# A change to a kernel

A Trainium2 kernel in raw Bass. Each change is traced through the code before it is run; then its result is given, and at the end why.

## The inputs

From the reference program:

~~~python
D_MODEL = 1024
BATCH = 1
SEQ = 1024
DEPTH = 1
DEC_BATCH = 8
DEC_SEQ = 16
PAST_LEN = 512
CHUNK = 64
Q_BLOCK = 128
EPS = 1e-6
D_FF = 2816
MLA_HEADS = 8
Q_LORA = 384
KV_LORA = 256
NOPE_DIM = 64
ROPE_DIM = 32
MLA_V_DIM = 64
ROPE_THETA = 10000.0
FOX_HEADS = 8
FOX_HEAD_DIM = 64
FOX_W = FOX_HEADS * FOX_HEAD_DIM
MIX_W = MLA_HEADS * MLA_V_DIM + FOX_W
IN_COLS = Q_LORA + KV_LORA + ROPE_DIM + 3 * FOX_W + FOX_HEADS
kernel_name = "mla_fox_macaron_streaming_step"
_drawn_inputs = setup_inputs
def setup_inputs(seed: int = 0) -> dict:
    key = jax.random.key(seed)
    ks = jax.random.split(key, 32)
    f32 = jnp.float32
    def nrm(k, shape, scale=1.0):
        return jax.random.normal(k, shape, f32) * scale
    def gain(k, n):
        return 1.0 + 0.02 * jax.random.normal(k, (DEPTH, n), f32)
    return {
        "x_prompt": nrm(ks[0], (BATCH, SEQ, D_MODEL)),
        "x_sample": nrm(ks[1], (DEC_BATCH, DEC_SEQ, D_MODEL)),
        "cache_mla_ckv": nrm(ks[2], (DEPTH, DEC_BATCH, PAST_LEN, KV_LORA)),
        "cache_mla_krope": nrm(ks[3], (DEPTH, DEC_BATCH, PAST_LEN, ROPE_DIM)),
        "cache_fox_k": nrm(ks[4], (DEPTH, DEC_BATCH, PAST_LEN, FOX_HEADS, FOX_HEAD_DIM)),
        "cache_fox_v": nrm(ks[5], (DEPTH, DEC_BATCH, PAST_LEN, FOX_HEADS, FOX_HEAD_DIM)),
        "cache_fox_logf": jax.nn.log_sigmoid(3.0 + nrm(ks[6], (DEPTH, DEC_BATCH, PAST_LEN, FOX_HEADS))),
        "g_ffn1_pre": gain(ks[7], D_MODEL),
        "g_ffn1_post": gain(ks[8], D_MODEL),
        "w_ffn1_gu": nrm(ks[9], (DEPTH, D_MODEL, 2 * D_FF), D_MODEL ** -0.5),
        "w_ffn1_down": nrm(ks[10], (DEPTH, D_FF, D_MODEL), D_FF ** -0.5),
        "g_mix_pre": gain(ks[11], D_MODEL),
        "g_mix_post": gain(ks[12], D_MODEL),
        "w_in": nrm(ks[13], (DEPTH, D_MODEL, IN_COLS), D_MODEL ** -0.5),
        "b_forget": 3.0 + 0.1 * nrm(ks[14], (DEPTH, FOX_HEADS)),
        "g_q_latent": gain(ks[15], Q_LORA),
        "w_q_up": nrm(ks[16], (DEPTH, Q_LORA, MLA_HEADS * (NOPE_DIM + ROPE_DIM)), Q_LORA ** -0.5),
        "g_kv_latent": gain(ks[17], KV_LORA),
        "w_kv_up": nrm(ks[18], (DEPTH, KV_LORA, MLA_HEADS * (NOPE_DIM + MLA_V_DIM)), KV_LORA ** -0.5),
        "w_out": nrm(ks[19], (DEPTH, MIX_W, D_MODEL), MIX_W ** -0.5),
        "g_ffn2_pre": gain(ks[20], D_MODEL),
        "g_ffn2_post": gain(ks[21], D_MODEL),
        "w_ffn2_gu": nrm(ks[22], (DEPTH, D_MODEL, 2 * D_FF), D_MODEL ** -0.5),
        "w_ffn2_down": nrm(ks[23], (DEPTH, D_FF, D_MODEL), D_FF ** -0.5),
    }
def setup_inputs(seed=0):
    import zlib
    import numpy as np
    out = dict(_drawn_inputs(seed))
    spreads = {}
    factors = {'g_ffn1_pre': 3.283,
     'g_ffn1_post': 4.945,
     'g_mix_post': 11.92,
     'g_q_latent': 8.0,
     'g_kv_latent': 3.02,
     'g_ffn2_pre': 21.505,
     'g_ffn2_post': 34.792,
     'cache_fox_logf': 4.089}
    for name, (base, spread) in spreads.items():
        noise = np.random.default_rng([zlib.crc32(name.encode()), seed]).standard_normal(out[name].shape)
        drawn = base * np.exp(spread * noise) if base else spread * noise
        out[name] = __import__('jax').numpy.asarray(drawn.astype(out[name].dtype))
    for name, factor in factors.items():
        out[name] = (out[name] * factor).astype(out[name].dtype)
    return out
~~~

## The kernel

This version passes the check below. Parts that the changes do not touch are left out, as marked.

~~~python
import numpy as np
import concourse.bass as bass
from concourse import mybir
from contextlib import ExitStack
F32, F32R, BF16 = mybir.dt.float32, mybir.dt.float32r, mybir.dt.bfloat16
ACT, ALU, AX = mybir.ActivationFunctionType, mybir.AluOpType, mybir.AxisListType
P = 128
D = 1024
KD = D // P
SEQ, DECB, DECT, PAST = 1024, 8, 16, 512
T = SEQ + DECB * DECT
TT = T // P
PT = SEQ // P
TG, GN = 3, T // 3
FF = 2816
FC = FF // P
FB = 2
NB = FC // FB
EPS = 1e-6
HALF = 512
class Tools:
# ... lines 22 to 25 left out
    def __exit__(self, *e):
        if self.sems and e[0] is None:
# ... lines 28 to 38 left out
        self.sems.append(self.ctx.enter_context(self.nc.semaphore(f"{self.tag}_{name}")))
        return self.sems[-1]
    def block(self):
        return self.nc.Block()
def plain(ap):
    return ap.bitcast(F32)
def split_product(pe, out, w_hi, w_lo, x_hi, x_lo, first, last):
    pe.matmul(out, w_hi, x_hi, start=first, stop=False)
    pe.matmul(out, w_hi, x_lo, start=False, stop=False)
    return pe.matmul(out, w_lo, x_hi, start=False, stop=last)
class Region:
    def __init__(self, nc, tag, start, size):
        self.nc, self.tag, self.at, self.end = nc, tag, start, start + size
    def take(self, name, shape, dt=F32):
        size = int(np.prod(shape[1:])) * 4
        assert self.at + size <= self.end
        part = self.nc.alloc_sbuf_tensor_at(f"{self.tag}_{name}", shape, dt, offset=self.at)
        self.at += size
        return part
class Boundary:
# ... lines 59 to 66 stand in the diff
        self.ssq, self.mean, self.root, self.rstd = [stats[:, n, :, :] for n in range(4)]
        self.gain_in = [k.sem(f"{name}_gain_in{m}") for m in range(2)]
        if pre is None:
            self.resid, self.normed_rows = self.resid + self.normed_rows, None
        self.ring = len(self.resid)
        self.resid_in = [k.sem(f"{name}_resid_in{m}") for m in range(self.ring)]
        self.squared, self.mean_ok, self.root_ok, self.rstd_ok, self.normed = [
            [k.sem(f"{name}_{n}_{m}") for m in ("post", "pre")] for n in ("squared", "mean_ok", "root_ok", "rstd_ok", "normed")]
        self.by_dve = 0 if pre is not None else 2
        self.summed, self.stored, self.flipped, self.hi_ok, self.lo_ok = [k.sem(f"{name}_{n}") for n in ("summed", "stored", "flipped", "hi_ok", "lo_ok")]
    def stages(self, s):
        return [(m, t) for m, t, on in ((0, s, self.post), (1, s - self.lag, self.pre)) if on and 0 <= t < TT]
    def load_first(self, sp):
        if self.post:
            sp.dma_start(self.gain[0], self.post[0].partition_broadcast(P)).then_inc(self.gain_in[0], 16)
            for t in range(self.ring):
                sp.dma_start(self.resid[t], self.post[2](t)).then_inc(self.resid_in[t], 16)
        if self.pre is not None:
            sp.dma_start(self.gain[1], self.pre.partition_broadcast(P)).then_inc(self.gain_in[1], 16)
    def load_and_store(self, sp, end=TT, start=0):
        for t in range(start, end):
            sp.wait_ge(self.summed, t + 1)
            sp.dma_start(self.post[3](t), self.acc[:, t, :]).then_inc(self.stored, 16)
            if t + self.ring < TT:
                sp.dma_start(self.resid[t % self.ring], self.post[2](t + self.ring)).then_inc(self.resid_in[t % self.ring], 16)
        if end == TT:
            sp.wait_ge(self.stored, 16 * TT)
    def act(self, act, s):
        for m, t in self.stages(s):
            if m == 1 and self.post:
                act.wait_ge(self.summed, t + 1)
            else:
                self.acc_ready(act, t)
            if t:
                act.wait_ge(self.squared[m], t)
            act.activation(self.junk[m], self.acc[:, t, :], ACT.Square, accum_out=self.ssq[:, m, t:t + 1]).then_inc(self.squared[m], 1)
# ... lines 103 to 110 stand in the diff
                               ACT.Copy).then_inc(self.hi_ok, 1)
    def dve(self, dve, s):
        for m, t in self.stages(s):
# ... lines 114 to 126 stand in the diff
        for m, t in self.stages(s):
            if t == 0:
                dve.wait_ge(self.gain_in[m], 16)
            if m and t >= 2:
                dve.wait_ge(self.flipped, 2 * (t - 2) + 2)
# ... lines 132 to 140 stand in the diff
        if t == TT - self.by_dve:
            eng.wait_ge(self.summed, t)
        eng.tensor_tensor(self.acc[:, t, :], self.acc[:, t, :], self.resid[t % self.ring], ALU.add).then_inc(self.summed, 1)
    def pool(self, pool, t):
        if t < TT - self.by_dve:
            self.add(pool, t)
    def pe(self, pe, t):
        pe.wait_ge(self.normed[1], t + 1)
        for h in range(2):
            if t >= 2:
                pe.wait_ge(self.lo_ok, 2 * (t - 2) + h + 1)
            for c in range(4):
                kk = 4 * h + c
                last = pe.transpose(self.flips[(2 * t + h) % 4][:, c * P:c * P + P], self.normed_rows[t % 2][:, kk * P:kk * P + P], self.ident[:, :])
            last.then_inc(self.flipped, 1)
def gate_up_source(w_gu):
    return w_gu.rearrange("(k p) (s f n) -> p k s f n", p=P, s=2, n=P)
def load_gate_up(sp, raw, w_gu, at, loaded):
    for s in range(2):
        sp.dma_start(raw[:, :, s * P:s * P + P], gate_up_source(w_gu)[:, :, s, at, :].rearrange("p k f n -> p (k f) n")).then_inc(loaded, 16)
def feed_forward(nc, tag, ident, acc, xT_hi, xT_lo, w_gu, w_down, gu_raw, gu_in, rows_of, entry_pre, exit_post, exit_pre, load_next):
    with Tools(nc, tag) as k:
# ... lines 163 to 166 left out
        def borrowed(*names):
            return [Region(nc, tag, starts[name], 2 * D * 4) for name in names]
        for j in range(FB):
            buffer(f"gu_raw{j}", [P, KD, 2 * P])
        gu_hi = [buffer(f"gu_hi{j}", [P, KD, 2 * P], F32R) for j in range(FB)]
        gu_lo = [buffer(f"gu_lo{j}", [P, KD, 2 * P], F32R) for j in range(FB)]
        dn_raw = buffer("dn_raw", [P, FB, D])
        dn_hi = buffer("dn_hi", [P, FB, D], F32R)
        dn_lo = buffer("dn_lo", [P, FB, D], F32R)
        a_hi = buffer("a_hi", [P, FB, T], F32R)
        a_lo = buffer("a_lo", [P, FB, T], F32R)
        silu = k.sb("silu", [P, 2, GN])
        prod = k.sb("prod", [P, 2, GN])
        gate_ps = k.ps("gate_ps", [P, 2, HALF])
        up_ps = k.ps("up_ps", [P, 2, HALF])
        DR = 3
        down_ps = k.ps("down_ps", [P, DR + 1, HALF])
        dn_in = k.sem("dn_in")
        hi_ok = k.sem("hi_ok")
        W = FB + 1
        lo_ok = k.sem("lo_ok")
        GU = FB * TG
        gu_ready = k.sem("gu_ready")
        silu_ok = k.sem("silu_ok")
        prod_ok = k.sem("prod_ok")
        a_hi_ok = k.sem("a_hi_ok")
        a_lo_ok = k.sem("a_lo_ok")
        DU = TT * 2
        down_ready = k.sem("down_ready")
        added = k.sem("added")
        bit_hi, bit_lo = k.sem("bit_hi"), k.sem("bit_lo")
# ... lines 198 to 210 stand in the diff
                         [gate_ps[:, 0, :], gate_ps[:, 1, :], up_ps[:, 0, :], up_ps[:, 1, :]])
        with k.block() as block:
            @block.sync
            def _(sp):
                def gate_up(i, ahead, j):
                    sp.wait_ge(lo_ok, i * W + (ahead * W + j + 1))
                    load_gate_up(sp, gu_raw[j], w_gu, bass.ds(i * FB + (ahead * FB + j), 1), gu_in[j])
                def down(i, ahead):
                    sp.wait_ge(lo_ok, i * W + (ahead * W + W))
                    sp.dma_start(dn_raw[:, :, :], dn_src[:, bass.ds(i * FB + ahead * FB, FB), :]).then_inc(dn_in, 16)
                if rows_of:
                    for t in range(TT):
# ... lines 223 to 230 stand in the diff
                        gate_up(i, 1, j)
                    down(i, 1)
                sp.wait_ge(gu_ready, LAST * GU + (2 * GU))
                leave.load_first(sp)
                load_next(sp)
                leave.load_and_store(sp)
            @block.gpsimd
            def _(pool):
                def gate_up(i, ahead, j):
                    pool.wait_ge(hi_ok, i * W + (ahead * W + j + 1))
                    pool.tensor_tensor(gu_lo[j][:, :, :], gu_raw[j][:, :, :], plain(gu_hi[j][:, :, :]), ALU.subtract).then_inc(lo_ok, 1)
                def down(i):
                    pool.wait_ge(hi_ok, i * W + W)
                    pool.tensor_tensor(dn_lo[:, :, :], dn_raw[:, :, :], plain(dn_hi[:, :, :]), ALU.subtract).then_inc(lo_ok, 1)
                pool.sem_inc(lo_ok, W)
                if not rows_of:
                    pool.wait_ge(lo_ok, W + 1)
                for j in range(0 if rows_of else 1, FB):
                    gate_up(0, 0, j)
                with pool.Fori(0, LAST) as i:
                    down(i)
                    for j in range(FB):
                        gate_up(i, 1, j)
                down(LAST)
                for s in range(TT):
# ... lines 256 to 287 stand in the diff
                units(LAST)
                for s in range(leave.steps):
# ... lines 290 to 304 stand in the diff
                        dst = acc[:, t, h * HALF:h * HALF + HALF]
                        dve.wait_ge(down_ready, i * DU + (1 + m + 1))
                        if first:
                            dve.tensor_copy(dst, down_ps[:, m % DR, :]).then_inc(added, 1)
                        else:
                            dve.tensor_tensor(dst, down_ps[:, m % DR, :], dst, ALU.add).then_inc(added, 1)
                dve.sem_inc(prod_ok, 2)
# ... lines 312 to 321 stand in the diff
                    units(i)
                    for t in range(TT):
                        down(i, t)
                units(LAST)
                for s in range(leave.steps + 1):
                    if s < TT:
                        down(LAST, s)
                    if s:
# ... lines 330 to 337 stand in the diff
                    pe.wait_ge(prod_ok, i * GU + (u + 1))
                    toks = slice(g * GN, g * GN + GN)
                    for s, bank in enumerate((gate_ps, up_ps)):
                        for kk in range(KD):
                            if bits and s == 0:
                                pe.wait_ge(bit_lo, kk + 1) if kk < KD - 1 else pe.wait_ge(lo_ok, W + 1)
                            last = split_product(pe, bank[:, u % 2, 0:GN], gu_hi[j][:, kk, s * P:s * P + P], gu_lo[j][:, kk, s * P:s * P + P],
                                                 xT_hi[:, kk, toks], xT_lo[:, kk, toks], kk == 0, kk == KD - 1)
# ... lines 346 to 355 stand in the diff
                        for j in range(FB):
# ... lines 357 to 378 stand in the diff
                        down(i, t)
                block_products(LAST)
                AFTER = 4
                for t in range(TT + AFTER):
                    if t < TT:
                        down(LAST, t)
                    if leave.pre is not None and t >= AFTER:
                        leave.pe(pe, t - AFTER)
QL, KVL, ROPE, NOPE, VD = 384, 256, 32, 64, 64
H = 8
FW = H * 64
QW = NOPE + ROPE
IN_COLS = QL + KVL + ROPE + 3 * FW + H
FOX_AT = QL + KVL + ROPE
GATE_AT = IN_COLS - H
QC, KC = QL // P, KVL // P
KH = KD // 2
def load_in_group(sp, raw, w_in, columns, loaded):
    src = w_in.rearrange("(k p) n -> p k n", p=P)
# ... lines 398 to 402 left out
def input_projection(nc, tag, w_in, raw, raw_at, first_in, xT_hi, xT_lo, fox_rows, cq, ckv, gate):
    cols = [[(FOX_AT + n * FW, FW)] for n in range(3)] + [[(0, QL), (GATE_AT, H)], [(QL, KVL + ROPE)]]
    width = [sum(w for _, w in c) for c in cols]
    NG = len(cols)
    R = 3
    with Tools(nc, tag) as k:
# ... lines 409 to 414 left out
        prod = k.ps("prod", [P, R, HALF])
        w_at = [first_in] + [[k.sem(f"w_at{n}{h}") for h in range(2)] for n in range(1, NG)]
        hi_ok = k.sem("hi_ok")
        lo_ok = k.sem("lo_ok")
# ... lines 419 to 422 left out
        with k.block() as block:
            @block.sync
            def _(sp):
                for n in range(NG):
                    if n + 1 < NG:
                        sp.wait_ge(lo_ok, KD * n + KD)
                        load_in_group(sp, raw, w_in, cols[n + 1], w_at[n + 1])
# ... lines 430 to 436 left out
            def _(act):
                for n in range(NG):
                    for c in range(KD):
                        h, kk = divmod(c, KH)
                        if kk == 0:
                            act.wait_ge(w_at[n][h], 16 * len(cols[n]))
                        if n:
                            act.wait_ge(piece_used, (n - 1) * (KD - 1) + c + 1) if c < KD - 1 else act.wait_ge(tile_ok, n * TT)
                        act.activation(hi[h][:, kk, 0:width[n]], raw[h][:, kk, 0:width[n]], ACT.Copy).then_inc(hi_ok, 1)
            @block.vector
            def _(dve):
                def split_low(n):
                    for c in range(KD):
                        h, kk = divmod(c, KH)
                        dve.wait_ge(hi_ok, n * KD + c + 1)
                        dve.tensor_tensor(lo[h][:, kk, 0:width[n]], raw[h][:, kk, 0:width[n]], plain(hi[h][:, kk, 0:width[n]]), ALU.subtract).then_inc(lo_ok, 1)
                dve.sem_inc(taken, R)
                split_low(0)
                for n in range(NG):
                    for t in range(TT):
                        if t == TT - 1 and n + 1 < NG:
                            split_low(n + 1)
                        dve.wait_ge(tile_ok, n * TT + t + 1)
                        if n < 3:
                            if n or t >= R:
                                dve.wait_ge(stored[t % R], 16 * (n * TT // R + t // R))
                            dve.tensor_copy(stage[:, t % R, :], prod[:, t % R, :]).then_inc(taken, 1)
                        elif n == 3:
                            dve.tensor_copy(gate[:, t, :], prod[:, t % R, QL:QL + H])
                            dve.tensor_copy(cq[:, t, :], prod[:, t % R, 0:QL]).then_inc(taken, 1)
                        else:
                            dve.tensor_copy(ckv[:, t, :], prod[:, t % R, 0:KVL + ROPE]).then_inc(taken, 1)
            @block.tensor
            def _(pe):
                def group(n, w):
                    for t in range(TT):
                        pe.wait_ge(taken, n * TT + (t + 1))
                        for c in range(KD):
                            h, kk = divmod(c, KH)
                            if t == 0:
                                pe.wait_ge(lo_ok, n * KD + (c + 1))
                            last = split_product(pe, prod[:, t % R, 0:w], xT_hi[:, c, t * P:t * P + P], xT_lo[:, c, t * P:t * P + P],
# ... lines 479 to 482 left out
                with pe.Fori(0, 3) as n:
# ... lines 484 to 486 left out
def latents(nc, tag, ident, cq, ckv, gate, g_q, g_kv, b_forget, w_q_up, w_kv_up, cos_sin, q_rows, kv_rows, region, krope, logf, ckv_out, krope_out, logf_out):
    R = 3
    HQ = H * QW // 2
    with Tools(nc, tag) as k:
# ... lines 491 to 496 left out
        q_raw, kv_raw = k.sb("q_raw", [P, QC, H * QW]), k.sb("kv_raw", [P, KC, D])
        q_hi, q_lo = k.sb("q_hi", [P, QC, H * QW], F32R), k.sb("q_lo", [P, QC, H * QW], F32R)
        kv_hi, kv_lo = k.sb("kv_hi", [P, KC, D], F32R), k.sb("kv_lo", [P, KC, D], F32R)
        cqT_hi, cqT_lo = region.take("cqT_hi", [P, R, QC, P], F32R), region.take("cqT_lo", [P, R, QC, P], F32R)
        junk = region.take("junk", [P, QL + KVL])
        ckvT_hi, ckvT_lo = k.sb("ckvT_hi", [P, R, KC, P], F32R), k.sb("ckvT_lo", [P, R, KC, P], F32R)
        flip = k.ps("flip", [P, 4, HALF])
        prod = k.ps("prod", [P, 4, HALF])
        w_at = [k.sem(f"w_at{n}") for n in range(2)]
        consts_in, w_hi, w_q_lo, w_kv_lo, squared, mean_ok, root_ok, rstd_ok, normed, flipped, hi_ok, lo_ok, made, taken, rotated, roped = [
            k.sem(n) for n in ("consts_in", "w_hi", "w_q_lo", "w_kv_lo", "squared", "mean_ok", "root_ok", "rstd_ok", "normed", "flipped", "hi_ok", "lo_ok",
# ... lines 508 to 514 left out
        with k.block() as block:
            @block.sync
            def _(sp):
# ... lines 518 to 527 left out
                sp.wait_ge(normed, 2 * TT)
# ... lines 529 to 531 left out
            def _(pool):
                pool.wait_ge(w_hi, 1)
                pool.tensor_tensor(q_lo[:, :, :], q_raw[:, :, :], plain(q_hi[:, :, :]), ALU.subtract).then_inc(w_q_lo, 1)
            @block.scalar
            def _(act):
                def evacuate(t):
                    for h in range(2):
                        n = made_by(t - 1) + h
                        act.wait_ge(made, n + 1)
                        act.activation(q_rows[:, t, h * HQ:h * HQ + HQ], prod[:, n % 4, 0:HQ], ACT.Copy).then_inc(taken, 1)
                    for h in range(2 if t < PT else 0):
                        n = made_by(t - 1) + 2 + h
                        act.wait_ge(made, n + 1)
                        act.activation(kv_rows[:, t, h * HALF:h * HALF + HALF], prod[:, n % 4, :], ACT.Copy).then_inc(taken, 1)
                def split_high(t):
                    for m, (_, _, hi, _, pieces) in enumerate(both):
# ... lines 548 to 550 left out
                        act.activation(hi[:, t % R, :, :], flip[:, (2 * t + m) % 4, 0:pieces * P].rearrange("p (k n) -> p k n", n=P), ACT.Copy).then_inc(hi_ok, 1)
                for t in range(TT + 2):
                    if t < TT:
                        if t:
                            act.wait_ge(squared, 2 * t)
                        for m, (rows, w, _, _, _) in enumerate(both):
                            act.activation(junk[:, m * QL:m * QL + w], rows[:, t, 0:w], ACT.Square, accum_out=ssq[:, t, m:m + 1]).then_inc(squared, 1)
                        act.wait_ge(mean_ok, 2 * t + 2)
                        act.activation(root[:, t, :], mean[:, t, :], ACT.Sqrt).then_inc(root_ok, 1)
                    for n, (raw, hi) in enumerate(((q_raw, q_hi), (kv_raw, kv_hi))):
                        if t == n:
                            act.wait_ge(w_at[n], 16)
                            act.activation(hi[:, :, :], raw[:, :, :], ACT.Copy).then_inc(w_hi, 1)
# ... lines 564 to 575 left out
            def _(dve):
                def split_low(t):
                    for m, (_, _, hi, lo, pieces) in enumerate(both):
                        dve.wait_ge(hi_ok, 2 * t + m + 1)
                        dve.tensor_tensor(lo[:, t % R, :, :], flip[:, (2 * t + m) % 4, 0:pieces * P].rearrange("p (k n) -> p k n", n=P),
                                          plain(hi[:, t % R, :, :]), ALU.subtract).then_inc(lo_ok, 1)
                def rope(t):
# ... lines 583 to 589 left out
                    for n, (x, y) in enumerate(((q1, c), (q2, s), (q1, s), (q2, c))):
                        last = dve.tensor_tensor(rot[:, n, :, :], x, y, ALU.mult)
                    last.then_inc(rotated, 1)
                    dve.wait_ge(rotated, t + 1)
                    dve.tensor_tensor(q1, rot[:, 0, :, :], rot[:, 1, :, :], ALU.subtract).then_inc(roped, 1)
                    dve.tensor_tensor(q2, rot[:, 2, :, :], rot[:, 3, :, :], ALU.add).then_inc(roped, 1)
                for t in range(TT + 2):
                    if t < TT:
                        dve.wait_ge(squared, 2 * t + 2)
                        for m, (_, w, _, _, _) in enumerate(both):
                            dve.tensor_scalar(mean[:, t, m:m + 1], ssq[:, t, m:m + 1], 1.0 / w, EPS, ALU.mult, ALU.add).then_inc(mean_ok, 1)
# ... lines 601 to 605 left out
                        for m, (rows, w, _, _, _) in enumerate(both):
                            gain = (gq_bc, gkv_bc)[m]
                            dve.scalar_tensor_tensor(rows[:, t, 0:w], rows[:, t, 0:w], rstd[:, t, m:m + 1], gain[:, :], ALU.mult, ALU.mult).then_inc(normed, 1)
                    if t == 1:
                        dve.wait_ge(w_hi, 2)
                        dve.tensor_tensor(kv_lo[:, :, :], kv_raw[:, :, :], plain(kv_hi[:, :, :]), ALU.subtract).then_inc(w_kv_lo, 1)
                    if 0 <= t - 1 < TT:
                        split_low(t - 1)
                    if t == 2:
                        c, s = cs[:, :, 0, :], cs[:, :, 1, :]
                        dve.tensor_tensor(rot_k[:, :, 0, :], x1, c, ALU.mult)
                        dve.tensor_tensor(rot_k[:, :, 1, :], x2, s, ALU.mult)
                        dve.tensor_tensor(rot_k[:, :, 2, :], x1, s, ALU.mult)
                        dve.tensor_tensor(rot_k[:, :, 3, :], x2, c, ALU.mult).then_inc(key_rotated, 1)
                        dve.wait_ge(key_rotated, 1)
                        dve.tensor_tensor(krope[:, :, 0:ROPE // 2], rot_k[:, :, 0, :], rot_k[:, :, 1, :], ALU.subtract).then_inc(key_roped, 1)
                        dve.tensor_tensor(krope[:, :, ROPE // 2:ROPE], rot_k[:, :, 2, :], rot_k[:, :, 3, :], ALU.add).then_inc(key_roped, 1)
                        dve.tensor_tensor(z[:, :, :], gate[:, :, :], bf_bc[:, :].unsqueeze(1).broadcast_to([P, TT, H]), ALU.add).then_inc(zed, 1)
                    if t == 7:
                        dve.wait_ge(lned, 1)
                        dve.scalar_tensor_tensor(logf[:, :, :], z[:, :, :], 0.0, lnp[:, :, :], ALU.min, ALU.subtract).then_inc(gated, 1)
# ... lines 627 to 629 left out
            def _(pe):
                def turn(t):
                    for m, (rows, _, _, _, pieces) in enumerate(both):
                        pe.wait_ge(normed, 2 * t + m + 1)
                        if t >= 2:
                            pe.wait_ge(lo_ok, 2 * (t - 2) + m + 1)
# ... lines 636 to 638 left out
                def up(t, m, w_hi_, w_lo_, width):
                    _, _, hi, lo, pieces = both[m]
                    pe.wait_ge(lo_ok, 2 * t + m + 1)
# ... lines 642 to 662 left out
KROWS = NM + PT
# ... lines 664 to 674 left out
def prompt_attention(nc, tag, ident, ident_bf, mask_bf, kdim, scale, loaded, load_count, stage_head, stage_ops, v_of, o_rows, o_at, load_next):
    with Tools(nc, tag) as k:
# ... lines 677 to 707 left out
        def prep_parts(b, r):
            st, hi, lo = (q_st, qT_hi, qT_lo) if r % 2 == 0 else (k_st, kT_hi, kT_lo)
            cols = slice(r // 2 * HALF, r // 2 * HALF + HALF)
            return st[b], hi[b][0:kdim, cols], lo[b][0:kdim, cols]
        with k.block() as block:
# ... lines 713 to 729 left out
            def _(act):
# ... lines 731 to 735 left out
                def preparation(n, b, step):
                    for r in PREP_AT.get(step, ()):
                        _, hi, _ = prep_parts(b, r)
                        act.wait_ge(prepared, n * PREP + (2 * PREP + r + 1))
                        act.activation(hi, turn[0:kdim, r % 2, :], ACT.Copy, scale=scale if r % 2 == 0 else 1.0).then_inc(prep_hi, 1)
                    if step in ROWS_AT:
                        g = ROWS_AT[step]
                        act.wait_ge(rows_ready, n * HALVES + (g + 1))
                        act.activation(qT_hi[b][NM:KROWS, g * HALF:g * HALF + HALF], turn[0:PT, g % 2, :], ACT.Copy).then_inc(maxima_hi, 1)
# ... lines 745 to 763 left out
            def _(dve):
                def preparation(n, b, step):
                    for r in PREP_AT.get(step, ()):
                        _, hi, lo = prep_parts(b, r)
                        dve.wait_ge(prep_hi, n * PREP + (r + 1))
                        dve.scalar_tensor_tensor(lo, turn[0:kdim, r % 2, :], scale if r % 2 == 0 else 1.0, plain(hi), ALU.mult, ALU.subtract).then_inc(turn_out[r % 2], 1)
# ... lines 770 to 773 left out
                    if step in ROWS_AT:
                        g = ROWS_AT[step]
                        cols = slice(g * HALF, g * HALF + HALF)
                        dve.wait_ge(maxima_hi, n * HALVES + (g + 1))
                        dve.tensor_tensor(qT_lo[b][NM:KROWS, cols], turn[0:PT, g % 2, :], plain(qT_hi[b][NM:KROWS, cols]), ALU.subtract).then_inc(turn_out[g % 2], 1)
                def normalise(n, b, h):
# ... lines 780 to 782 left out
                    dve.tensor_tensor(o_rows[:, h * HT:h * HT + HT, bass.ds(n * VD + o_at, VD)], out[:, h, :, 0:VD],
                                      inverse[:, b, h, :].unsqueeze(2).broadcast_to([P, HT, VD]), ALU.mult).then_inc(o_taken, 1)
# ... lines 785 to 791 left out
                def clear(b):
                    for x in (qT_hi, qT_lo, kT_lo, kT_hi):
                        rows = slice(kdim // 32 * 32, KROWS)
                        if x is not kT_hi:
                            dve.memset(plain(x[b][rows, :]), 0.0).then_inc(rows_cleared, 1)
                        else:
                            if NM > rows.start:
                                dve.memset(plain(x[b][rows.start:NM, :]), 0.0)
                            dve.memset(plain(x[b][NM:KROWS, :]), 1.0).then_inc(rows_cleared, 1)
# ... lines 801 to 812 left out
            def _(pe):
# ... lines 814 to 819 left out
                def preparation(n, b, step):
# ... lines 821 to 828 left out
                    for t in MAX_AT.get(step, ()):
# ... lines 830 to 834 left out
                        cols = (t + 1) * P
# ... lines 836 to 896 left out
def load_fox_rows(sp, fox_rows, rows, loaded):
    for n in range(3):
        sp.dma_start(rows[n][:, :, :], fox_rows[n, 0:SEQ, :].rearrange("(t p) n -> p t n", p=P)).then_inc(loaded, 16)
def fox_prompt(nc, ident, ident_bf, mask_bf, tri, ones, logf, rows, loaded, o_rows, load_next):
    scale = 64 ** -0.5
    with Tools(nc, "decay") as k:
        q_decay = k.sb("q_decay", [P, PT, H, 2])
        k_decay = k.sb("k_decay", [P, PT, H, 2])
        with Tools(nc, "cumsum") as c:
# ... lines 906 to 910 left out
            before = c.sb("before", [P, PT, H])
            summed, step = c.sem("summed"), c.sem("step")
            with k.block() as block:
# ... lines 914 to 919 left out
                def _(dve):
# ... lines 921 to 930 left out
                    dve.tensor_tensor(cum_lo[:, :, :], cum[:, :, :], plain(cum_hi[:, :, :]), ALU.subtract).then_inc(step, 1)
# ... lines 932 to 935 left out
        def stage(pool, n, q_st, k_st, done):
            pool.tensor_copy(q_st[:, :, 0:64], rows[0][:, :, bass.ds(n * 64, 64)]).then_inc(done, 1)
            pool.tensor_copy(q_st[:, :, 64:66].unsqueeze(2), q_decay[:, :, bass.ds(n, 1), :]).then_inc(done, 1)
            pool.memset(q_st[:, :, 66:68], 1 / scale).then_inc(done, 1)
            pool.tensor_copy(k_st[:, :, 0:64], rows[1][:, :, bass.ds(n * 64, 64)]).then_inc(done, 1)
# ... lines 941 to 962 left out
def sample_setup(nc, ident, q_sample, select, rows_in, load_first_keys, s):
    with Tools(nc, "setup") as k:
# ... lines 965 to 974 left out
        with k.block() as block:
# ... lines 976 to 1024 left out
            def _(dve):
# ... lines 1026 to 1058 left out
                dve.tensor_tensor_scan(cum[:, :], ones[:, :], logs[:, :], 0.0, ALU.mult, ALU.add).then_inc(scanned, 1)
# ... lines 1060 to 1067 left out
def sample_attention(nc, ident, ident_bf, mask_bf, head_pick, s, cache_ckv, cache_krope, cache_fk, cache_fv, fox_rows, ckv_out, o_rows, prompt_rows, prompt_loaded, keys_in):
    with Tools(nc, "dec") as k:
# ... lines 1070 to 1111 left out
        flips = [([P, c, "ckv"], ckvT[:, c, :]) for c in range(KC)] + [([ROPE, 0, "kr"], krT[:, :])] + [([P, c, "fk"], fkT[:, c, :]) for c in range(4)]
# ... lines 1113 to 1118 left out
        with k.block() as block:
# ... lines 1120 to 1187 left out
            def _(dve):
                def maxima(i2, b):
                    for m in range(2):
                        dve.wait_ge(s_ready, i2 * 4 + (4 + 2 * b + m + 1))
                        dve.tensor_reduce(nmax[:, b, m:m + 1], span[m], axis=AX.X, op=ALU.max, negate=True).then_inc(max_ok if m else raw_max, 1)
                        if m == 0:
                            dve.wait_ge(raw_max, i2 * 2 + (b + 1))
                            dve.tensor_scalar(nmax[:, b, 0:1], nmax[:, b, 0:1], QW ** -0.5, None, ALU.mult).then_inc(max_ok, 1)
# ... lines 1196 to 1222 left out
            def _(pe):
# ... lines 1224 to 1258 left out
                def stream(i, b, follows):
# ... lines 1260 to 1276 left out
                    for m in range(2):
# ... lines 1278 to 1280 left out
                        rows, new_rows, w = (ckv[b], cn[b], KVL) if m == 0 else (fv[b], vn[b], FW)
# ... lines 1282 to 1291 left out
        with Tools(nc, "back") as e:
# ... lines 1293 to 1297 left out
            units = [(b, m) for b in range(DECB) for m in range(2)]
# ... lines 1299 to 1335 left out
def output_projection(nc, tag, ident, w_out, raw, raw_at, w_at, xT_hi, xT_lo, acc, post, pre, load_next):
    with Tools(nc, tag) as k:
# ... lines 1338 to 1343 left out
        prod = k.ps("prod", [P, 2, HALF])
# ... lines 1345 to 1347 left out
        w_hi, flipped, hi_ok, lo_ok, made, taken = [k.sem(n) for n in ("w_hi", "flipped", "hi_ok", "lo_ok", "made", "taken")]
# ... lines 1349 to 1357 left out
        with k.block() as block:
# ... lines 1359 to 1391 left out
            def _(dve):
                def split_low(t):
                    for h in range(2):
                        dve.wait_ge(hi_ok, 2 * t + h + 1)
                        dve.tensor_tensor(xT_lo[:, 4 * h:4 * h + 4, t * P:t * P + P], flip[:, h, :].rearrange("p (k n) -> p k n", k=4),
                                          plain(xT_hi[:, 4 * h:4 * h + 4, t * P:t * P + P]), ALU.subtract).then_inc(lo_ok, 1)
# ... lines 1398 to 1436 left out
def layer(nc, x_prompt, x_sample, cache_ckv, cache_krope, cache_fk, cache_fv, cache_logf, g1_pre, g1_post, w1_gu, w1_down,
# ... lines 1438 to 1445 left out
    with Tools(nc, "all") as k:
# ... lines 1447 to 1468 left out
        xT_hi, xT_lo = k.sb("xT_hi", [P, KD, T], F32R), k.sb("xT_lo", [P, KD, T], F32R)
# ... lines 1470 to 1569 left out
    for rows, lead in ((slice(0, SEQ), (1, 1, SEQ)), (slice(SEQ, T), (1, DECB, DECT))):
# ... lines 1571 to 1573 left out
~~~

## The check

Each version is built for the chip and then run in the instruction-level simulator with its race detector on. The run must end, and the outputs must be finite and agree with the reference within bounds. A version can fail by a data race, a semaphore race, a deadlock, NaN or inf, wrong values, a read of memory that it has not written, or a refusal by the build. The simulator fills memory that was never written with NaN and refuses most reads of bytes that still belong to an earlier tile.

## Change 1, to the kernel above

~~~diff
--- before.py
+++ after.py
@@ -59,8 +59,15 @@
     def __init__(self, k, name, acc, acc_ready, ident, xT_hi, xT_lo, post, pre, buffers, flips):
         self.acc, self.acc_ready, self.ident, self.xT_hi, self.xT_lo = acc, acc_ready, ident, xT_hi, xT_lo
         self.post, self.pre, self.flips = post, pre, flips
-        self.gain, self.resid, self.normed_rows, self.junk = [
-            [buffers[i].take(f"{name}_{what}{m}", [P, D])[:, :] for m in range(2)] for i, what in enumerate(("gain", "resid", "normed", "junk"))]
+        self.flush = None if post else TT // TG - 1
+        def rows(region, what, m):
+            return region.take(f"{name}_{what}{m}", [P, D])[:, :]
+        if post:
+            self.gain, self.resid, self.normed_rows, self.junk = [
+                [rows(buffers[i], what, m) for m in range(2)] for i, what in enumerate(("gain", "resid", "normed", "junk"))]
+        else:
+            self.gain, self.junk = [[None, rows(buffers[0], what, 1)] for what in ("gain", "junk")]
+            self.normed_rows, self.resid = [rows(buffers[1], "normed", m) for m in range(2)], []
         self.lag = 2 if post else 0
         self.steps = TT + (self.lag + 2 if pre else 0)
         stats = k.sb(f"{name}_stats", [P, 4, 2, TT])
@@ -103,8 +110,7 @@
         for m, t in self.stages(s):
             act.wait_ge(self.mean_ok[m], t + 1)
             act.activation(self.root[:, m, t:t + 1], self.mean[:, m, t:t + 1], ACT.Sqrt).then_inc(self.root_ok[m], 1)
-        t = s - self.lag - 1
-        if self.pre is not None and 0 <= t < TT:
+        for t in self.split_at(s, 1):
             for h in range(2):
                 act.wait_ge(self.flipped, 2 * t + h + 1)
                 act.activation(self.xT_hi[:, 4 * h:4 * h + 4, t * P:t * P + P], self.flips[(2 * t + h) % 4].rearrange("p (k n) -> p k n", k=4),
@@ -114,13 +120,9 @@
             factor = 1.0 if m else self.post[1]
             dve.wait_ge(self.squared[m], t + 1)
             dve.tensor_scalar(self.mean[:, m, t:t + 1], self.ssq[:, m, t:t + 1], 1.0 / (D * factor ** 2), EPS / factor ** 2, ALU.mult, ALU.add).then_inc(self.mean_ok[m], 1)
-        t = s - self.lag - 2
-        if self.pre is not None and 0 <= t < TT:
-            for h in range(2):
-                cols = slice(t * P, t * P + P)
-                dve.wait_ge(self.hi_ok, 2 * t + h + 1)
-                dve.tensor_tensor(self.xT_lo[:, 4 * h:4 * h + 4, cols], self.flips[(2 * t + h) % 4].rearrange("p (k n) -> p k n", k=4),
-                                  plain(self.xT_hi[:, 4 * h:4 * h + 4, cols]), ALU.subtract).then_inc(self.lo_ok, 1)
+        late = s - self.lag == self.flush
+        if not late:
+            self.split_low(dve, s)
         for m, t in self.stages(s):
             dve.wait_ge(self.root_ok[m], t + 1)
             dve.reciprocal(self.rstd[:, m, t:t + 1], self.root[:, m, t:t + 1]).then_inc(self.rstd_ok[m], 1)
@@ -132,9 +134,25 @@
             dve.wait_ge(self.rstd_ok[m], t + 1)
             dst = self.normed_rows[t % 2] if m else self.acc[:, t, :]
             dve.scalar_tensor_tensor(dst, self.acc[:, t, :], self.rstd[:, m, t:t + 1], self.gain[m], ALU.mult, ALU.mult).then_inc(self.normed[m], 1)
+        if late:
+            self.split_low(dve, s)
         if s == TT - 1:
             for t in range(TT - self.by_dve, TT):
                 self.add(dve, t)
+    def split_low(self, dve, s):
+        for t in self.split_at(s, 2):
+            for h in range(2):
+                cols = slice(t * P, t * P + P)
+                dve.wait_ge(self.hi_ok, 2 * t + h + 1)
+                dve.tensor_tensor(self.xT_lo[:, 4 * h:4 * h + 4, cols], self.flips[(2 * t + h) % 4].rearrange("p (k n) -> p k n", k=4),
+                                  plain(self.xT_hi[:, 4 * h:4 * h + 4, cols]), ALU.subtract).then_inc(self.lo_ok, 1)
+    def split_at(self, s, behind):
+        t = s - self.lag
+        if self.pre is None:
+            return []
+        if t == self.flush:
+            return range(t - behind, t + 1)
+        return [t - behind] if 0 <= t - behind < TT and not (self.flush is not None and self.flush - behind < t - behind <= self.flush) else []
     def add(self, eng, t):
         eng.wait_ge(self.normed[0], t + 1)
         eng.wait_ge(self.resid_in[t % self.ring], 16 * (t // self.ring + 1))
@@ -198,13 +216,17 @@
         row_in = [k.sem(f"row_in{t}") for t in range(TT if rows_of else 0)]
         dn_src = w_down.rearrange("(f p) n -> p f n", p=P)
         LAST = NB - 1
+        BY_BLOCK = [(j, g) for j in range(FB) for g in range(TG)]
+        BY_TOKENS = [(j, g) for g in range(TG) for j in range(FB)]
+        FIRST = BY_TOKENS if rows_of else BY_BLOCK
+        EARLY = (6, 7) if rows_of else ()
         def row_there(act, t):
             if rows_of:
                 act.wait_ge(row_in[t], 16)
         def row_summed(act, t):
             act.wait_ge(added, LAST * DU + (DR + 2 * t + 2))
         entry = Boundary(k, "entry", acc, row_there, ident, xT_hi, xT_lo, None, entry_pre,
-                         borrowed("dn_hi", "dn_lo", "a_hi", "a_lo"),
+                         borrowed("dn_hi", "dn_lo"),
                          [down_ps[:, n, :] for n in range(4)]) if rows_of else None
         leave = Boundary(k, "exit", acc, row_summed, ident, xT_hi, xT_lo, exit_post, exit_pre,
                          borrowed("gu_raw0", "gu_raw1", "gu_hi0", "gu_hi1"),
@@ -223,8 +245,8 @@
                         sp.dma_start(acc[:, t, :], rows_of(t)).then_inc(row_in[t], 16)
                         if t == 0:
                             entry.load_first(sp)
-                        if t in (2, TT - 1):
-                            gate_up(0, 0, t // (TT - 1))
+                        if t in (2, 3):
+                            gate_up(0, 0, t - 2)
                 down(0, 0)
                 with sp.Fori(0, LAST) as i:
                     for j in range(FB):
@@ -256,32 +278,35 @@
                     leave.pool(pool, s)
             @block.scalar
             def _(act):
-                def gate_up(i, ahead, j):
+                def gate_up(i, ahead, j, after=None):
                     act.wait_ge(gu_in[j], i * 32 + (ahead * 32 + 32))
-                    act.wait_ge(gu_ready, i * GU + (ahead * GU + TG * (j + 1)))
+                    act.wait_ge(gu_ready, i * GU + (ahead * GU + (TG * (j + 1) if after is None else after)))
                     act.activation(gu_hi[j][:, :, :], gu_raw[j][:, :, :], ACT.Copy).then_inc(hi_ok, 1)
-                def units(i):
-                    for j in range(FB):
-                        for g in range(TG):
-                            u = j * TG + g
-                            act.wait_ge(gu_ready, i * GU + (GU + u + 1))
-                            act.activation(silu[:, u % 2, :], gate_ps[:, u % 2, 0:GN], ACT.Silu).then_inc(silu_ok, 1)
-                            act.wait_ge(prod_ok, i * GU + (2 + u + 1))
-                            act.activation(a_hi[:, j, g * GN:g * GN + GN], prod[:, u % 2, :], ACT.Copy).then_inc(a_hi_ok, 1)
-                        if j == 0:
+                def units(i, order=BY_BLOCK, start=0, end=GU):
+                    for u, (j, g) in list(enumerate(order))[start:end]:
+                        act.wait_ge(gu_ready, i * GU + (GU + u + 1))
+                        act.activation(silu[:, u % 2, :], gate_ps[:, u % 2, 0:GN], ACT.Silu).then_inc(silu_ok, 1)
+                        act.wait_ge(prod_ok, i * GU + (2 + u + 1))
+                        act.activation(a_hi[:, j, g * GN:g * GN + GN], prod[:, u % 2, :], ACT.Copy).then_inc(a_hi_ok, 1)
+                        if u == TG - 1:
                             act.wait_ge(dn_in, i * 16 + 16)
                             act.wait_ge(down_ready, i * DU + 1)
                             act.activation(dn_hi[:, :, :], dn_raw[:, :, :], ACT.Copy).then_inc(hi_ok, 1)
                 for s in range(entry.steps if entry else 0):
                     entry.act(act, s)
-                    if s in (2, 6):
-                        gate_up(0, 0, s // 6)
+                    if s in (2, 3):
+                        gate_up(0, 0, s - 2)
+                    if s in EARLY:
+                        units(0, FIRST, s - 6, s - 5)
                 if not entry:
                     act.wait_ge(gu_in[0], 32)
                     for kk in range(KD):
                         act.activation(gu_hi[0][:, kk, :], gu_raw[0][:, kk, :], ACT.Copy).then_inc(bit_hi if kk < KD - 1 else hi_ok, 1)
                     gate_up(0, 0, 1)
-                with act.Fori(0, LAST) as i:
+                units(0, FIRST, len(EARLY))
+                for j in range(FB):
+                    gate_up(0, 1, j, FIRST.index((j, TG - 1)) + 1)
+                with act.Fori(1, LAST) as i:
                     units(i)
                     for j in range(FB):
                         gate_up(i, 1, j)
@@ -290,15 +315,13 @@
                     leave.act(act, s)
             @block.vector
             def _(dve):
-                def units(i):
-                    for j in range(FB):
-                        for g in range(TG):
-                            u = j * TG + g
-                            dve.wait_ge(silu_ok, i * GU + (u + 1))
-                            dve.tensor_tensor(prod[:, u % 2, :], up_ps[:, u % 2, 0:GN], silu[:, u % 2, :], ALU.mult).then_inc(prod_ok, 1)
-                            dve.wait_ge(a_hi_ok, i * GU + (u + 1))
-                            dve.tensor_tensor(a_lo[:, j, g * GN:g * GN + GN], prod[:, u % 2, :], plain(a_hi[:, j, g * GN:g * GN + GN]),
-                                              ALU.subtract).then_inc(a_lo_ok, 1)
+                def units(i, order=BY_BLOCK, start=0, end=GU):
+                    for u, (j, g) in list(enumerate(order))[start:end]:
+                        dve.wait_ge(silu_ok, i * GU + (u + 1))
+                        dve.tensor_tensor(prod[:, u % 2, :], up_ps[:, u % 2, 0:GN], silu[:, u % 2, :], ALU.mult).then_inc(prod_ok, 1)
+                        dve.wait_ge(a_hi_ok, i * GU + (u + 1))
+                        dve.tensor_tensor(a_lo[:, j, g * GN:g * GN + GN], prod[:, u % 2, :], plain(a_hi[:, j, g * GN:g * GN + GN]),
+                                          ALU.subtract).then_inc(a_lo_ok, 1)
                 def down(i, t, first=False):
                     for h in range(2):
                         m = 2 * t + h
@@ -312,10 +335,12 @@
                 dve.sem_inc(added, DR)
                 for s in range(entry.steps if entry else 0):
                     entry.dve(dve, s)
+                    if s in EARLY:
+                        units(0, FIRST, s - 6, s - 5)
                 for kk in range(0 if entry else KD):
                     dve.wait_ge(bit_hi, kk + 1) if kk < KD - 1 else dve.wait_ge(hi_ok, 1)
                     dve.tensor_tensor(gu_lo[0][:, kk, :], gu_raw[0][:, kk, :], plain(gu_hi[0][:, kk, :]), ALU.subtract).then_inc(bit_lo if kk < KD - 1 else lo_ok, 1)
-                units(0)
+                units(0, FIRST, len(EARLY))
                 for t in range(TT):
                     down(0, t, True)
                 with dve.Fori(1, LAST) as i:
@@ -330,8 +355,7 @@
                         leave.dve(dve, s - 1)
             @block.tensor
             def _(pe):
-                def gate_up(i, j, g, between=lambda s: None):
-                    u = j * TG + g
+                def gate_up(i, j, g, u, between=lambda s: None):
                     bits = not rows_of and isinstance(i, int) and (i, j, g) == (0, 0, 0)
                     if g == 0 and not bits:
                         pe.wait_ge(lo_ok, i * W + (W + j + 1))
@@ -346,10 +370,10 @@
                         if s == 1:
                             last.then_inc(gu_ready, 1)
                         between(s)
-                def down(i, t):
+                def down(i, t, order=BY_BLOCK):
                     if t == 0:
                         pe.wait_ge(lo_ok, i * W + (W + W))
-                    pe.wait_ge(a_lo_ok, i * GU + ((FB - 1) * TG + t * P // GN + 1))
+                    pe.wait_ge(a_lo_ok, i * GU + (order.index((FB - 1, t * P // GN)) + 1))
                     for h in range(2):
                         m = 2 * t + h
                         pe.wait_ge(added, i * DU + (m + 1))
@@ -357,22 +381,23 @@
                             last = split_product(pe, down_ps[:, m % DR, :], a_hi[:, j, t * P:t * P + P], a_lo[:, j, t * P:t * P + P],
                                                  dn_hi[:, j, h * HALF:h * HALF + HALF], dn_lo[:, j, h * HALF:h * HALF + HALF], j == 0, j == FB - 1)
                         last.then_inc(down_ready, 1)
-                def block_products(i, first=False):
-                    for j in range(FB):
-                        for g in range(TG):
-                            if first and entry and j == 0:
-                                size = TT // TG
-                                for t in range(g * size + (2 if g else 0), (g + 1) * size):
-                                    entry.pe(pe, t)
-                                pe.wait_ge(entry.lo_ok, 2 * (g + 1) * size)
-                                gate_up(i, j, g, lambda s: entry.pe(pe, (g + 1) * size + s) if g + 1 < TG else None)
-                            else:
-                                gate_up(i, j, g)
+                def block_products(i, order=BY_BLOCK):
+                    size = TT // TG
+                    for u, (j, g) in enumerate(order):
+                        if order is BY_BLOCK:
+                            gate_up(i, j, g, u)
+                        elif j == 0:
+                            for t in range(0 if g else size):
+                                entry.pe(pe, t)
+                            pe.wait_ge(entry.lo_ok, 2 * (g + 1) * size)
+                            gate_up(i, j, g, u, lambda s: entry.pe(pe, (g + 1) * size + s) if g + 1 < TG else None)
+                        else:
+                            gate_up(i, j, g, u, lambda s: entry.pe(pe, (g + 1) * size + 2) if g + 1 < TG and s == 0 else None)
                 pe.sem_inc(gu_ready, GU)
                 pe.sem_inc(down_ready, 1)
-                block_products(0, True)
+                block_products(0, FIRST)
                 for t in range(TT):
-                    down(0, t)
+                    down(0, t, FIRST)
                 with pe.Fori(1, LAST) as i:
                     block_products(i)
                     for t in range(TT):
~~~

### Trace

1. The hunks in order.
 - Boundary.__init__: `flush` is None with post, else TT//TG-1 = 2. The entry takes gain1 and junk1 from buffers[0], normed0/1 from buffers[1], and resid is empty.
 - act: the hi split iterates `split_at(s, 1)`.
 - dve: the lo split moves to `split_low`, placed late when s - lag == flush.
 - feed_forward: FIRST/BY_TOKENS orders, EARLY = (6, 7), entry borrows dn_hi and dn_lo only.
 - sync: gate_up(0,0,j) at t = 2, 3.
 - scalar: gate_up at s = 2, 3; units(0) early at s = 6, 7; first trip peeled; Fori(1, LAST).
 - vector: early units likewise. tensor: token order in the first block, entry.pe interleaved.

2. Constants: T = 1152, TT = 9, TG = 3, GN = 384, FB = 2, NB = 11, LAST = 10, GU = 6, DU = 18, W = 3. For the entry, post is None: lag 0, steps = 9+2 = 11, so s runs 0..10.

3. Does `split_at` name each tile once, in order? behind=1: s=0 gives t-behind=-1, none. s=1: 0, and flush-1 = 1 < 0 is false, so [0]. s=2: range(1,3) = 1,2. s=3: value 2, with 1<2<=2 excluded, so []. s=4: 3; on to s=9: 8; s=10: 9 is out of range. All of 0..8 once. behind=2: s=2: range(0,3) = 0,1,2. s=3: value 1, 0<1<=2 excluded. s=4: value 2 excluded. s=5: 3; s=10: 8. All once. With flush None the exit reduces to the old [t-behind] test, and `late` compares an integer with None, so False. For exit with pre None, split_at returns [], as before.

4. Does the flush at s=2 deadlock? ScalarE at s=2: Square of tile 2, waits mean_ok 3, Sqrt, then hi of tiles 1 and 2, waiting flipped 4 and 6. VectorE at s=2: mean(2), rstd(2), normed(2), then lo of 0,1,2. But normed(2) has `if m and t >= 2: dve.wait_ge(self.flipped, 2)`, needing transposes of tile 0, which need only normed 1. PE tile 2 needs `lo_ok >= 2*(0)+h+1`, that is lo of tile 0, done by VectorE after normed(2), with hi of tile 0 done by ScalarE at s=1. Then flipped reaches 6, hi(2) runs, and lo(2) runs. The late placement is what allows this.

5. Flip banks: tile t half h uses (2t+h)%4; tile 2 uses 0,1, freed by lo of tile 0 through the PE wait. Tile 1 uses 2,3. Hi and lo of tile 1 do not conflict: lo waits hi_ok. At the flush lo of tile 0 reads bank 0 while ScalarE may handle hi of tile 1 in bank 2. Different banks.

6. normed_rows and s=3: normed(3) waits flipped 4, transposes of tile 1, issued by PE in the opening loop `range(size)` = 0,1,2. PE then waits entry.lo_ok 6, reached at s=2. gate_up(0, j=0, g=0) follows, waiting lo_ok W+0+1 = 4.

7. Who raises lo_ok to 4? Pool: sem_inc W = 3, then gate_up(0,0,0) waits hi_ok 1, from ScalarE gate_up at s=2, which follows hi(1), hi(2). That needs gu_in[0] 32, and gu_ready `GU*0 + TG*1 = 3`, met by the initial 6. gate_up j=1 at s=3 needs gu_ready 6, met. sync: gate_up(0,0,j) waits lo_ok j+1 = 1, 2, met by the initial Pool increment of 3. Pool's order 0, 1 matches hi_ok 1, 2.

8. entry.pe placement by the PE. u=0 (0,0): between(0): pe(3), between(1): pe(4). u=1 (1,0): between(0): pe(5), s==0 only. u=2 (0,1): the loop is empty (range(0)), wait entry.lo_ok 12, then pe(6), pe(7). u=3 (1,1): pe(8). u=4 (0,2): wait lo_ok 18. u=5.
 The order is 0..8, so flipped counts hold.

9. ScalarE and VectorE against that. At s=3: normed(3) waits flipped 4, available. s=3 splits nothing. s=4: ScalarE hi(3) waits flipped 8, that is pe(3), after the gate half of u=0. VectorE s=4: normed(4) waits flipped 6, met; split_low s=4 is empty. PE pe(4) needs normed 5, and lo_ok 2*(2)+h+1 = 6, met. s=5: hi(4) flipped 10, lo(3), normed(5) waits flipped 8. pe(5) at u=1 needs normed 6 and lo(3) = 8. Both come at s=5.
 s=6: hi(5) waits flipped 12 = pe(5), within u=1 after its gate half. VectorE lo(4), normed(6) waits flipped 10. Then the early unit u=0 on both.

10. Early unit u=0 at s=6: ScalarE waits gu_ready 7, increment at the end of u=0's up half, issued before pe(4) is called. Silu, then prod_ok 3 with the initial 2. VectorE runs units(0,FIRST,0,1) after entry.dve(6). Good. At s=7: ScalarE hi(6) waits flipped 14 = pe(6), inside u=2, which first needs entry.lo_ok 12 = lo(5), VectorE at s=7 (split_at(7,2) = 5), and hi(5) by ScalarE at s=6. PE at u=2 also has its PSUM-reuse wait. The bank u%2 = 0 is freed by unit 0, done early at s=6: this is why EARLY exists. pe(6) needs normed 7 (s=6) and lo(4) (s=6). Closed.
 VectorE s=7: mean(7) needs Square(7), issued by ScalarE after unit 0; lo(5); normed(7) waits flipped 2*5+2 = 12, pe(5). Fine. Then unit u=1, gu_ready 8.

11. s=8: ScalarE Square(8), hi(7) waits flipped 16 = pe(7) at u=2's second between; needs normed 8 and lo(5). VectorE lo(6), normed(8) waits flipped 14. pe(8) inside u=3: u=3 needs prod_ok for bank 1, `i*GU + (u+1)` = 4 = initial 2 + units 0 and 1. Met at s=7. u=2 needs 3. Met at s=6. s=9: hi(8) waits flipped 18 = pe(8), lo(7). s=10: lo(8). u=4 waits prod_ok 5, unit 2, which ScalarE and VectorE run after the entry loops; entry.lo_ok 18 is done by then. No cycle.

12. Does dve at s == TT-1 add anything on the entry? `for t in range(TT - self.by_dve, TT)`: by_dve is 0 because pre is given, so an empty range. self.resid empty gives ring 0 and no resid_in semaphores; `load_first` skips post, and the modulo by ring is never reached. self.gain[1], junk[1] and normed_rows are defined; stages yields only m=1. With entry_pre set, the `pre is None` branch is not taken.

13. Borrowed memory. Each region is 2*D*4 = 8192 bytes, two [P,1024] fp32 rows of 4096. gain1 and junk1 fill dn_hi; normed0/1 fill dn_lo. a_hi and a_lo are now free for early units, which write a_hi at s=6. dn_hi is first written by ScalarE at `u == TG - 1` = 2, in units(0, FIRST, 2), after the entry loop. The junk Squares are on ScalarE itself, the last at s=8; the wait squared is done by mean_ok. The gain reads are VectorE's normed(8), and ScalarE has passed flipped 18 which implies normed 9. dn_lo: Pool's down(0) waits hi_ok 3, raised after dn_hi; its normed rows were read by pe(8), covered through flipped 18 at ScalarE. The write follows.

14. hi_ok counts: 1, 2 from gate_up, 3 from dn_hi, then gate_up(0,1,j) gives 4, 5. Pool: down(0) 3, gate_up(0,1,j) waits 4, 5. For the peeled ScalarE gate_up: gu_in 64; gu_ready = 6 + FIRST.index((j,2))+1. FIRST token order: (0,2) at 4, (1,2) at 5, so 11 and 12. Block order gives index 2 and 5: 9 and 12, as before. The last reader of gu_hi[0] is u=4. gu_raw[0] reload waits lo_ok. Pool's gu_lo[0] write waits hi_ok 4, after gu_ready 11. Closed.

15. Does PE's weight wait cover gu_hi[1]? `g == 0` with j=1 at u=1: lo_ok 5. Pool's lo_ok 4, 5 come from gate_up 0, 1. Good. dn wait for down: lo_ok 6. dn_hi needs dn_in 16 and down_ready 1, the PE's own increment.
 In sync, down(0,0) waits lo_ok 3, initial; dn_raw is not borrowed.

16. down(0,t,FIRST): order.index((1, t*128//384))+1: (1,0) is 1 so 2, (1,1) is 3 so 4, (1,2) is 5 so 6. Both j halves of that token group precede. a_lo_ok is incremented in the same order by VectorE. Block order gives 3+g+1, as before.

17. PSUM sharing: entry flips are down_ps banks 0..3; down(0,0) writes bank 0 after a_lo_ok 2 and added 1. The last flip readers are lo(8) on VectorE, banks 0,1, and lo(7), banks 2,3. PE's u=4 waited entry.lo_ok 18, before down. The hi readers precede lo. Closed.
 gate_ps and up_ps are separate tensors, so early Silu shares no bank with flips.

18. xT_hi column races: hi(t) writes columns of tile 3..5 while PE reads tiles 0..2 for u=0 and u=1. Disjoint. u=2 reads tiles 3..5 after lo_ok 12, u=3 the same, while tiles 6..8 are written. Disjoint.

19. Second FFN, rows_of None: FIRST = BY_BLOCK, EARLY = (), `order is BY_BLOCK` true, so entry is never used. The first-trip `bits` case keeps (0,0,0). ScalarE's gate_up(0,0,1) waits 6. units(0, FIRST, 0) covers all six. For rows_of set, bits is false, as before. Semaphore waits at Fori start 1: units(i) with dn wait `i*16+16`, `i*DU+1`: i=1 gives 32 and 19, met by 1+18 downs. The initial trip count shift is correct, 9 trips.

20. prod reuse: prod[:, u%2] in unit u is read by a_hi and a_lo of unit u-2. VectorE writes prod for u=2 after a_hi_ok 1, waited earlier. Silu(2) overwrites silu slot 0 after prod_ok 3. Identical to the old chain even when split by entry work.
 Same-engine read of the sync input: `acc` rows are loaded by row_in in unchanged order.

21. Late order in `dve`: in the exit, split_low stays before reciprocal. Unseen line between 127 and 131 of Boundary.dve are context waits only. Semaphore race on entry.lo_ok or flipped: single incrementing engine each.

22. The riskiest new access is dn_hi written over the entry's gain and junk now that they share it; hi(8)'s wait on flipped 18 closes it. The second risk, PE stuck in u=2 or u=3, is closed by units 0 and 1 at s=6 and 7. No fault was found; the forecast is that it passes.

Verdict before the run: it passes the check (chance of passing: 88 in 100).

### Result

The version passed the check. It also gave the right result on a Trainium2 chip.

## Why change 1 passed

A near version failed with a data race:

~~~text
RaceCondition: Single-core race (core 0)
WRITE(ffn1_a_hi) without proper synchronization with prior op READ(ffn1_entry_normed1_85) which is PE instruction #202, but this WRITE is only synchronized with PE instructions through #176.
Prior Instruction I-1327 :  PE Matmult out=[dt.float32@ffn1_down_ps_set+1152:[[2048, 128], [1, 128]]] in=[dt.float32@all_ident_set:[[128, 128], [1, 128]], dt.float32@ffn1_entry_normed1_85_set+128:[[1024, 128], [1, 128]]] start_tensor_calc=True stop_tensor_calc=True is_transpose=True tile_size=(128, 128) tile_position=(0, 0) 
[cut]
~~~

From that version to this one:

~~~diff
--- before.py
+++ after.py
@@ -61,6 +61,12 @@
         self.post, self.pre, self.flips = post, pre, flips
         self.flush = None if post else TT // TG - 1
-        self.gain, self.resid, self.normed_rows, self.junk = [
-            [buffers[i].take(f"{name}_{what}{m}", [P, D])[:, :] for m in range(2)] for i, what in enumerate(("gain", "resid", "normed", "junk"))]
+        def rows(region, what, m):
+            return region.take(f"{name}_{what}{m}", [P, D])[:, :]
+        if post:
+            self.gain, self.resid, self.normed_rows, self.junk = [
+                [rows(buffers[i], what, m) for m in range(2)] for i, what in enumerate(("gain", "resid", "normed", "junk"))]
+        else:
+            self.gain, self.junk = [[None, rows(buffers[0], what, 1)] for what in ("gain", "junk")]
+            self.normed_rows, self.resid = [rows(buffers[1], "normed", m) for m in range(2)], []
         self.lag = 2 if post else 0
         self.steps = TT + (self.lag + 2 if pre else 0)
@@ -221,5 +227,5 @@
             act.wait_ge(added, LAST * DU + (DR + 2 * t + 2))
         entry = Boundary(k, "entry", acc, row_there, ident, xT_hi, xT_lo, None, entry_pre,
-                         borrowed("dn_hi", "dn_lo", "a_hi", "a_lo"),
+                         borrowed("dn_hi", "dn_lo"),
                          [down_ps[:, n, :] for n in range(4)]) if rows_of else None
         leave = Boundary(k, "exit", acc, row_summed, ident, xT_hi, xT_lo, exit_post, exit_pre,
~~~

The change runs units 0 and 1 inside the entry loop (`EARLY = (6, 7)`), so ScalarE writes `a_hi` while PE is still transposing normalised rows. It holds because the entry now takes its rows from `borrowed("dn_hi", "dn_lo")`: gain and junk fill `dn_hi`, the two normed rows fill `dn_lo`. `dn_hi` is first written at `if u == TG - 1`, unit 2, after the entry loop. There ScalarE has passed flipped 18, the last transpose. Pool writes `dn_lo` only after hi_ok 3.

The near version borrowed `"dn_hi", "dn_lo", "a_hi", "a_lo"`, with normed rows in `a_hi`. Its message names WRITE(ffn1_a_hi) against a PE READ of entry_normed1. The pair is unit 1's copy at s=7: slot (1,0) starts at byte 4608 and normed1 at 4096, so it covers normed1's elements from 128, the offset in the message. ScalarE had then waited only for flipped 14 (tile 6). Bank 2 and the odd row slot fit every odd tile; the PE order picks tile 7. Counting matmuls and transposes, tile 6 ends at #176, unit 2's up half takes 24 more, and #202 is tile 7's second transpose, which nothing orders before that write.

The rule comes from the message and the code: a borrowed buffer's new owner must be ordered after every read and write of the borrowed rows. The chip run also gave the right result.

The trace in hindsight. The forecast was right. Step 13 decided it: it places all entry rows in `dn_hi` and `dn_lo` and notes "a_hi and a_lo are now free for early units", which is the near version's race. Steps 6 to 11 recount correctly: flipped 4 to 18, entry.lo_ok 12 and 18, prod_ok 3 to 5.

Step 21 is false in "Unseen line between 127 and 131 of Boundary.dve are context waits only": those lines are printed, namely the stage loop, the `gain_in` wait and the `flipped` wait, 2 * (t - 2) + 2. No verdict rested on it.

The pass settles the doubts on a stuck PE in units 2 and 3 and on the `dn_hi` overwrite for this run.

To carry over. When work is moved earlier into a phase that borrows buffers, list every buffer the moved work writes and check, by byte range, that every read or write of a borrowed row there is ordered before that write.
